# A change to a kernel

A Trainium2 kernel in raw Bass. Each change is traced through the code before it is run; then its result is given, and at the end why.

## The inputs

From the reference program:

~~~python
D_MODEL = 1024
BATCH = 1
SEQ = 512
DEPTH = 1
DEC_BATCH = 8
DEC_SEQ = 4
PAST_LEN = 512
PAGE_SIZE = 128
ATTN_W = D_MODEL // 2
POOL_W = D_MODEL - ATTN_W
HEAD_DIM = 64
QK_HEAD = 2 * HEAD_DIM
VAL_DIM = 2 * HEAD_DIM
N_HEADS = ATTN_W // VAL_DIM
QK_W = N_HEADS * QK_HEAD
POOL_WINDOWS = (2, 4, 8, 16)
N_POOL_GROUPS = len(POOL_WINDOWS)
POOL_GROUP_W = POOL_W // N_POOL_GROUPS
POOL_BUF = max(POOL_WINDOWS) - 1
IN_W = POOL_W + 2 * QK_W + N_HEADS * VAL_DIM
MIX_W = POOL_W + N_HEADS * VAL_DIM
N_EXPERTS = 32
TOP_K = 4
D_FF = D_MODEL
SWIGLU_LIMIT = 7.0
SWIGLU_ALPHA = 1.702
EXPERT_BLOCK = 128
Q_BLOCK = 128
RMS_EPS = 1e-6
NEG_INF = -1e30
kernel_name = 'hymba_pool_diffattn_moe_step'
_drawn_inputs = setup_inputs
def setup_inputs(seed: int = 0) -> dict:
    key = jax.random.key(seed)
    ks = jax.random.split(key, 26)
    f32 = jnp.float32
    n_pages = PAST_LEN // PAGE_SIZE
    n_used = DEC_BATCH * n_pages
    n_phys = n_used + max(1, n_used // 4)
    def nrm(k, shape, s):
        return jax.random.normal(k, shape, f32) * s
    page_table = jax.random.permutation(ks[5], n_phys)[:n_used].reshape(DEC_BATCH, n_pages).astype(jnp.int32)
    return {
        'x_prompt': nrm(ks[0], (BATCH, SEQ, D_MODEL), 1.0),
        'x_sample': nrm(ks[1], (DEC_BATCH, DEC_SEQ, D_MODEL), 1.0),
        'state_pool': nrm(ks[2], (DEPTH, DEC_BATCH, POOL_BUF, POOL_W), 1.0),
        'cache_k': nrm(ks[3], (DEPTH, n_phys, PAGE_SIZE, N_HEADS, QK_HEAD), 1.0),
        'cache_v': nrm(ks[4], (DEPTH, n_phys, PAGE_SIZE, N_HEADS, VAL_DIM), 1.0),
        'page_table': page_table,
        'norm1_g': 1.0 + nrm(ks[6], (DEPTH, D_MODEL), 0.02),
        'w_in': nrm(ks[7], (DEPTH, D_MODEL, IN_W), D_MODEL ** -0.5),
        'pool_w': nrm(ks[8], (DEPTH, N_POOL_GROUPS, POOL_GROUP_W, POOL_GROUP_W), POOL_GROUP_W ** -0.5),
        'pool_scale': 1.0 + nrm(ks[9], (DEPTH, POOL_W), 0.1),
        'lambda_q1': nrm(ks[10], (DEPTH, HEAD_DIM), 0.1),
        'lambda_k1': nrm(ks[11], (DEPTH, HEAD_DIM), 0.1),
        'lambda_q2': nrm(ks[12], (DEPTH, HEAD_DIM), 0.1),
        'lambda_k2': nrm(ks[13], (DEPTH, HEAD_DIM), 0.1),
        'subln_g': 1.0 + nrm(ks[14], (DEPTH, VAL_DIM), 0.02),
        'w_out': nrm(ks[15], (DEPTH, MIX_W, D_MODEL), MIX_W ** -0.5),
        'norm2_g': 1.0 + nrm(ks[16], (DEPTH, D_MODEL), 0.02),
        'router_w': nrm(ks[17], (DEPTH, D_MODEL, N_EXPERTS), D_MODEL ** -0.5),
        'router_b': nrm(ks[18], (DEPTH, N_EXPERTS), 0.01),
        'w1': nrm(ks[19], (DEPTH, N_EXPERTS, D_MODEL, 2 * D_FF), D_MODEL ** -0.5),
        'b1': nrm(ks[20], (DEPTH, N_EXPERTS, 2 * D_FF), 0.01),
        'w2': nrm(ks[21], (DEPTH, N_EXPERTS, D_FF, D_MODEL), D_FF ** -0.5),
        'b2': nrm(ks[22], (DEPTH, N_EXPERTS, D_MODEL), 0.01),
        'normf_g': 1.0 + nrm(ks[23], (D_MODEL,), 0.02),
    }
def setup_inputs(seed=0):
    import zlib
    import numpy as np
    out = dict(_drawn_inputs(seed))
    spreads = {}
    factors = {'lambda_q1': 3.948, 'b1': 8.0, 'b2': 8.0, 'normf_g': 2.903}
    for name, (base, spread) in spreads.items():
        noise = np.random.default_rng([zlib.crc32(name.encode()), seed]).standard_normal(out[name].shape)
        drawn = base * np.exp(spread * noise) if base else spread * noise
        out[name] = jnp.asarray(drawn.astype(out[name].dtype))
    for name, factor in factors.items():
        out[name] = (out[name] * factor).astype(out[name].dtype)
    return out
~~~

## The kernel

This version passes the check below. Parts that the changes do not touch are left out, as marked.

~~~python
from contextlib import ExitStack
import numpy as np
import concourse.bass as bass
from concourse import mybir
ALU = mybir.AluOpType
ACT = mybir.ActivationFunctionType
F32 = mybir.dt.float32
F32R = mybir.dt.float32r
I32 = mybir.dt.int32
U32 = mybir.dt.uint32
AX = mybir.AxisListType.X
P = 128
D = 1024
SEQ = 512
NB = 8
NS = 4
NTOK = SEQ + NB * NS
TILES = [(0, 128), (128, 128), (256, 128), (384, 128), (512, 32)]
NT = len(TILES)
H = 4
HD = 64
# ... lines 22 to 27 left out
KT = D // P
# ... lines 29 to 33 left out
SLOPES = [2.0 ** (-8.0 * (h + 1) / H) for h in range(H)]
MASKED = 1e34
RAW, RING = 4, 4
CH = 2048
# ... lines 38 to 40 left out
TABLE = NE + 3
SPARE = NE + 2
UNUSED = 65536.0
A_V, A_QT, A_KT, A_DIST = 0, 2560, 4736, 6912
# ... lines 45 to 51 stand in the diff
A_RT, A_TRI, A_CUM = 5376, 5888, 10240
A_LAM, A_GSUB = 12864, 13120
ARENA = 13312
SLOT_H = (0, 1, 3, 4, 2)
# ... lines 56 to 110 left out
def build(nc, a):
# ... lines 112 to 117 left out
    with ExitStack() as ctx:
        def sb(name, shape, dt=F32):
            return ctx.enter_context(nc.sbuf_tensor(name, shape, dt))
        def sem(name):
            return ctx.enter_context(nc.semaphore(name))
        raw = sb("raw", [P, RAW, CH])
# ... lines 124 to 132 left out
        st = sb("stats", [P, 64])
# ... lines 134 to 149 left out
        ps = ctx.enter_context(nc.psum_tensor("ps", [P, 8, 512], F32))
        def A(at, *shape):
            n = int(np.prod(shape))
            v = ar[:, at:at + n]
            if len(shape) == 2:
                v = v.rearrange("p (a b) -> p a b", a=shape[0])
            if len(shape) == 3:
                v = v.rearrange("p (a b c) -> p a b c", a=shape[0], b=shape[1])
            return v
        ident = cst[:, C_ID:C_ID + P]
        lamv, gsub = A(A_LAM, 4 * HD), A(A_GSUB, P)
        slots = A(6784, P)
        rbias, lgt, sel, oh4, kv4 = A(A_RT, NE), A(A_RT + 32, NE), A(A_RT + 64, NT, NE), A(A_RT + 224, 4, NE), A(A_RT + 352, 4, NE)
        before = A(A_CUM, NT + 1, NE)
        tri, ones = A(A_TRI, P), A(A_TRI + P, P)
        iota = cst[:, C_IOTA:C_IOTA + 640]
        v_nat, q_t, k_t = A(A_V, NT, 512), A(A_QT, H, NTOK), A(A_KT, H, NTOK)
        dist, dist_s = A(A_DIST, 512), A(A_DIST + 512, 576)
        k_nat, u_smp = A(A_KN, NT, 512), A(A_US, 512)
        u_nat = raw[:, 3, :].rearrange("p (t n) -> p t n", t=4)
        band = A(A_BAND, 4, 3, P)
        sband = A(A_BAND + 1536, 4, 2, 32)
        x_buf = raw[:, 1, :].rearrange("p (a n) -> p a n", a=2)
        xn, g1 = [raw[:, 2, 0:D], A(A_XN, D)], raw[:, 2, D:2 * D]
# ... lines 174 to 184 stand in the diff
        g2, h2_t, rw = A(A_G2, D), A(A_H2T, 2, D), A(A_RW, KT, NE)
        h2 = raw[:, 3, :].rearrange("p (a n) -> p a n", a=2)
        sq1, sq2 = A(A_SQ1, D), A(A_SQ2, D)
# ... lines 188 to 193 stand in the diff
            return src.rearrange("p h (b x) -> p h b x", x=32)[:, :, :, 0:NS]
        x_hi, x_lo = t_hi[:, :, 0:P], t_lo[:, :, 0:P]
        act_hi, act_lo = t_hi[:, :, P:2 * P], t_lo[:, :, P:2 * P]
        neglam = st[:, 0:1]
        s_x = [sem(f"x_loaded{i}") for i in range(2)]
        s_cst = sem("constants_loaded")
        s_g1 = sem("g1_loaded")
        s_late = sem("pool_inputs_loaded")
        s_raw = [sem(f"raw_loaded{i}") for i in range(RAW)]
        s_hi, s_lo = sem("hi_done"), sem("lo_done")
        s_pad, s_ss, s_rt, s_xn, s_tp = sem("pads_zeroed"), sem("squares_summed"), sem("root_done"), sem("xn_done"), sem("xn_transposed")
        s_th, s_tl = sem("xt_hi_done"), sem("xt_lo_done")
        s_dve, s_act_c, s_pool_c = sem("dve_chain"), sem("act_chain"), sem("pool_chain")
        s_bh, s_lam, s_lame = sem("bias_rounded"), sem("lambda_dots"), sem("lambda_exps")
        s_z, s_ze = sem("z_unit_done"), sem("z_unit_out")
        s_kt, s_kte = sem("k_transposed"), sem("kt_out")
        s_d, s_de, s_po, s_ph, s_pl = sem("pool_diff"), sem("pool_diff_out"), sem("pool_lin"), sem("pool_hi"), sem("pool_lo")
        s_sc, s_sb, s_mx, s_e = sem("scores_done"), sem("scores_biased"), sem("max_done"), sem("exp_done")
        s_a, s_atr, s_ate, s_pv = sem("weights_done"), sem("weights_transposed"), sem("weights_t_out"), sem("pv_done")
        s_os, s_or, s_on, s_ot, s_oh_, s_ol = (sem(n) for n in ("o_squares", "o_root", "o_normed", "o_transposed", "o_hi", "o_lo"))
        s_pg = [sem(f"pages_loaded{i}") for i in range(3)]
        s_qb, s_kp, s_kc, s_sss = sem("q_blocks"), sem("pages_used"), sem("page_t_out"), sem("sample_scores")
        s_smx, s_se, s_sa, s_ptr, s_pe = (sem(n) for n in ("sample_max", "sample_exp", "sample_weights", "sample_wt", "sample_wt_out"))
# ... lines 217 to 222 stand in the diff
        s_bs = sem("bias_selector")
        s_pc = sem("chunk_multiplied")
        s_g, s_s, s_l, s_t, s_ac = sem("glu_clamped"), sem("sigmoid_done"), sem("lin_clamped"), sem("gated"), sem("act_done")
        s_at, s_ah, s_al = sem("act_transposed"), sem("act_hi_done"), sem("act_lo_done")
        s_ye, s_sca = sem("y_out"), sem("rows_scattered")
# ... lines 228 to 234 stand in the diff
            return PRO + W1C + PER * (m - 1)
        def second(m):
            return PRO + W1C + PER * m + W1C
        EXTRA = PRO + PER * NE
        assert EXTRA % RAW == 0 and EXTRA % RING == 0 and PRO % RAW == 0
        def slot_count(g, off):
            return g * 2, off
        class Chunks:
# ... lines 243 to 246 left out
            def slot(self, j):
                return (self.base + j) % RING
# ... lines 249 to 266 left out
        def _(sp):
# ... lines 268 to 273 left out
            def load_pro(g):
# ... lines 275 to 277 left out
                sp.dma_start(raw[:, 0, :].rearrange("p (k n) -> p k n", k=KT), src).then_inc(s_raw[0], 16)
            load_x(0)
            sp.dma_start(g1, a["norm1_g"].to_broadcast([P, D])).then_inc(s_g1, 16)
# ... lines 281 to 287 left out
            for half in range(2):
                rows = slice(NE * half, NE * half + NE)
                sp.dma_start(ar[rows, 0:2 * D], a["b1"][0]).then_inc(s_cst, 16)
                sp.dma_start(ar[rows, 2 * D:3 * D], a["b2"][0]).then_inc(s_cst, 16)
            for i, n in enumerate(("lambda_q1", "lambda_k1", "lambda_q2", "lambda_k2")):
                sp.dma_start(lamv[:, i * HD:(i + 1) * HD], a[n].to_broadcast([P, HD])).then_inc(s_cst, 16)
# ... lines 294 to 300 left out
            sp.wait_ge(s_xn, NT)
# ... lines 302 to 307 left out
            def load_pages(cache, b, s):
                if s == 0:
                    sp.wait_ge(s_lo, PRO)
                if s == 1:
                    sp.wait_ge(s_po, 4)
                if s >= 3:
                    sp.wait_ge(s_kp, H * (s - 2))
# ... lines 315 to 321 left out
            def load_expert(ck, j, e, k, second_half):
                if second_half:
                    src = a["w2"][0][bass.ds(e, 1), 256 * k:256 * k + 256, :].rearrange("a (k p) n -> p (a k) n", p=P)
                    dst = raw[:, ck.raw_slot(j), :].rearrange("p (k n) -> p k n", k=2)
                else:
                    src = a["w1"][0][bass.ds(e, 1), P * k:P * k + P, :].rearrange("a p n -> (a p) n")
                    dst = raw[:, ck.raw_slot(j), :]
                return sp.dma_start(dst, src).then_inc(s_raw[ck.raw_slot(j)], 16)
            start = Chunks(PRO, 0)
            for j in range(W1C):
                if j == 0:
                    sp.wait_ge(s_kp, 2 * NB * H)
                if j == 3:
                    sp.wait_ge(s_h2t, NT)
                    sp.wait_ge(s_h2d, 16 * NT)
# ... lines 337 to 366 left out
            sp.dma_start(raw[:, 3, 0:D], a["normf_g"].rearrange("(a n) -> a n", a=1).to_broadcast([P, D])).then_inc(s_gf, 16)
            y_rows = y_dram.rearrange("(t k) d -> t (k d)", k=TOPK)
            for t, (r, n) in enumerate(TILES):
                sp.dma_start(choices[t][0:n, :], y_rows[r:r + n, :]).then_inc(s_fy[t], 16)
            y_out = [(a["y_prompt"].rearrange("b t d -> (b t) d"), 128 * t) for t in range(4)] + [(a["y_sample"].rearrange("b t d -> (b t) d"), 0)]
# ... lines 372 to 378 stand in the diff
        def _(pool):
            pool.memset(t_hi[:, :, NTOK:640].bitcast(F32), 0.0)
            pool.memset(t_lo[:, :, NTOK:640].bitcast(F32), 0.0)
# ... lines 382 to 385 left out
            pool.dma_start(a["new_pool_prompt"][0, 0], u_nat[P - BUF:P, 3, :]).then_inc(s_ust, 16)
            pool.dma_start(a["new_pool_sample"][0, :, BUF - NS:BUF, :], u_smp[0:32, :]).then_inc(s_ust, 16)
            pool.dma_start(a["new_pool_sample"][0, :, 0:BUF - NS, :], a["state_pool"][0, :, NS:BUF, :]).then_inc(s_outp, 16)
            def store(nat, prompt, sample):
                pool.dma_start(a[prompt][0, 0].rearrange("(t p) h d -> p t (h d)", p=P), nat[:, 0:4, :]).then_inc(s_outp, 16)
                pool.dma_start(a[sample][0].rearrange("b t h d -> (b t) (h d)"), nat[0:32, 4, :]).then_inc(s_outp, 16)
            pool.wait_ge(s_ze, LAST_UNIT[5])
# ... lines 393 to 404 stand in the diff
                pool.dma_start(h_res[0:n, SLOT_H[t], :], src[r:r + n, :]).then_inc(signal, 16)
            reload_x(0, s_xr[0])
            reload_x(1, s_xr[0])
            pool.wait_ge(s_qb, 2)
            pool.wait_ge(s_sss, NB * H)
            reload_x(2, s_xr[1])
            reload_x(3, s_xr[1])
            pool.dma_start(g2, a["norm2_g"].to_broadcast([P, D])).then_inc(s_late2, 16)
# ... lines 413 to 415 left out
            pool.wait_ge(s_kp, 2 * NB * H)
            reload_x(4, s_xr[2])
            for t, (r, n) in enumerate(TILES):
# ... lines 419 to 422 left out
            pool.wait_ge(s_lge, NT)
            pool.wait_ge(s_tab, 3)
            pool.wait_ge(s_h2d, 16 * NT)
            def alone():
                pool.sem_inc(s_carry, 1)
            def make_onehot(m, column, rows, chain):
# ... lines 429 to 435 left out
                for t in range(NT):
                    last = pool.tensor_scalar(onehot[:, t, :], rows, rank_c[:, t:t + 1], None, ALU.is_equal)
                last.then_inc(s_ohd, 1)
# ... lines 439 to 450 left out
            def gated(m, half):
# ... lines 452 to 456 left out
                pool.tensor_tensor(tmp[:, cols], glu[:, cols], sig[:, cols], ALU.mult).then_inc(s_t, 1)
# ... lines 458 to 460 left out
                pool.tensor_tensor(act[:, cols], tmp[:, cols], lin[:, cols], ALU.mult).then_inc(s_ac, 1)
# ... lines 462 to 492 left out
            def further(e, r, i):
# ... lines 494 to 499 left out
                for half in range(2):
                    gated(i + NE, half)
                scatter(i + NE, SPARE, chain + 3)
# ... lines 503 to 508 stand in the diff
                n = TILES[t][1]
                act_e.wait_ge(s_gm, t + 1)
                act_e.activation(gate[0:n, t, :], top[0:n, 0:4], ACT.Exp, bias=st[0:n, 44:45], accum_out=st[0:n, 45:46]).then_inc(s_ge, 1)
            def split_hi(slot_raw, slot, loaded):
                act_e.wait_ge(s_raw[slot_raw], loaded)
                act_e.activation(hi[:, slot, :], raw[:, slot_raw, :], ACT.Copy).then_inc(s_hi, 1)
            def pro_hi(g):
                if g >= RING:
                    act_e.wait_ge(s_z, LAST_UNIT[g - RING])
                split_hi(0, g % RING, 16 * (g + 1))
            def norm1_sums(t):
                n = TILES[t][1]
                act_e.wait_ge(s_x[t % 2], 16 * (t // 2 + 1))
                act_e.activation(sq1[0:n, :], x_buf[0:n, t % 2, :], ACT.Square, accum_out=st[0:n, 2 + t:3 + t]).then_inc(s_ss, 1)
                act_e.wait_ge(s_ss, t + 1)
                act_e.activation(st[0:n, 8 + t:9 + t], st[0:n, 2 + t:3 + t], ACT.Sqrt, scale=1.0 / D, bias=eps[0:n]).then_inc(s_rt, 1)
            act_e.wait_ge(s_g1, 32)
            norm1_sums(0)
            for t, (_, n) in enumerate(TILES):
                if t + 1 < NT:
                    norm1_sums(t + 1)
                act_e.wait_ge(s_tp, t + 1)
                if t == 0:
                    act_e.wait_ge(s_pad, 1)
                src = ps[:, 2 * (t % 2):2 * (t % 2) + 2, :].rearrange("p b (k c) -> p (b k) c", c=P)[:, :, 0:n]
# ... lines 534 to 542 stand in the diff
            for i, (c, kind, t, part) in enumerate(UNITS):
# ... lines 544 to 550 stand in the diff
                    h = 2 * (c - 2) + t
                    n = NTOK // 2
                    act_e.activation(q_t[:, h, n * part:n * part + n], ps[:, bank, 0:n], ACT.Copy, scale=HD ** -0.5).then_inc(s_ze, 1)
                else:
                    n = TILES[t][1]
                    col = 256 * (c % 2)
                    dst = {"u": u_nat, "k": k_nat, "v": v_nat}[kind]
                    dst = u_smp[0:n, col:col + 256] if kind == "u" and t == 4 else dst[0:n, t, col:col + 256]
                    act_e.activation(dst, ps[0:n, bank, 0:256], ACT.Copy).then_inc(s_ze, 1)
                if i + 1 in LAST_UNIT:
                    pro_hi(LAST_UNIT.index(i + 1) + RING)
            def pool_diff(g):
                act_e.wait_ge(s_d, g + 1)
                if g >= 2:
                    act_e.wait_ge(s_po, g - 1)
                act_e.activation(d_t[g % 2][:, 0:512], ps[:, 2 * (g % 2), :], ACT.Copy)
                act_e.activation(d_t[g % 2][:, 512:544], ps[:, 2 * (g % 2) + 1, 0:32], ACT.Copy).then_inc(s_de, 1)
            def pool_hi(g):
                act_e.wait_ge(s_po, g + 1)
                b = 4 + 2 * (g % 2)
                act_e.activation(t_hi[:, g, 0:512], ps[:, b, :], ACT.Copy, scale=psc[:, g:g + 1])
                act_e.activation(t_hi[:, g, 512:544], ps[:, b + 1, 0:32], ACT.Copy, scale=psc[:, g:g + 1]).then_inc(s_ph, 1)
# ... lines 573 to 578 left out
            def o_root(i, n):
                act_e.wait_ge(s_os, i + 1)
                act_e.activation(st[0:n, 28:32], st[0:n, 28:32], ACT.Sqrt, scale=1.0 / P, bias=eps[0:n]).then_inc(s_or, 1)
            def o_hi(i):
                act_e.wait_ge(s_ot, i + 1)
                src = ps[:, 7, :].rearrange("p (h c) -> p h c", c=P)
                if i < 4:
                    act_e.activation(t_hi[:, 4:8, P * i:P * i + P], src, ACT.Copy).then_inc(s_oh_, 1)
                else:
                    act_e.activation(sample_cols(t_hi, i - 4), every_32(src), ACT.Copy).then_inc(s_oh_, 1)
            def weights_t(i):
# ... lines 590 to 593 left out
                act_e.activation(at_sb[:, i % 2, 0:nk], ps[:, 4 + i % 2, 0:nk], ACT.Copy).then_inc(s_ate, 1)
            for i in range(17):
                if i < 16:
                    nk = P * (i // 4 + 1)
                    act_e.wait_ge(s_mx, i + 1)
                    for c in range(2):
                        w = pr[:, 2 * (i % 2) + c, 0:nk]
                        e = act_e.activation(w, w, ACT.Exp, bias=st[:, 20 + 2 * (i % 2) + c:21 + 2 * (i % 2) + c],
                                             accum_out=st[:, 24 + 2 * (i % 2) + c:25 + 2 * (i % 2) + c])
                    e.then_inc(s_e, 1)
                if i >= 1:
                    weights_t(i - 1)
                    if i >= 6 and i % 4 == 2:
# ... lines 607 to 622 stand in the diff
            start = Chunks(PRO, 0)
            def norm2_sums(t):
                n = TILES[t][1]
                act_e.wait_ge(s_he, 4 * t + 4)
                act_e.activation(sq2[0:n, :], h_res[0:n, SLOT_H[t], :], ACT.Square, accum_out=st[0:n, 36 + t:37 + t]).then_inc(s_n2, 1)
                act_e.wait_ge(s_n2, t + 1)
                act_e.activation(st[0:n, 36 + t:37 + t], st[0:n, 36 + t:37 + t], ACT.Sqrt, scale=1.0 / D, bias=eps[0:n]).then_inc(s_r2, 1)
            def h2_out(t):
                n = TILES[t][1]
# ... lines 632 to 635 left out
                act_e.activation(h2_t[:, t % 2, :].rearrange("p (k c) -> p k c", c=P)[:, :, 0:n], src, ACT.Copy).then_inc(s_h2e, 1)
# ... lines 637 to 655 left out
            def expert_hi(ck, j):
                act_e.wait_ge(s_pc, ck.number(j) - PRO - RING + 1)
                split_hi(ck.raw_slot(j), ck.slot(j), ck.loaded(j))
            def rows_hi(m, src_sem, done, dst):
                act_e.wait_ge(src_sem, m + 1)
                src = ps[:, 6:8, :].rearrange("p b (k c) -> p (b k) c", c=P)
                act_e.activation(dst, src, ACT.Copy).then_inc(done, 1)
            def selector(dst, e):
                return act_e.activation(dst[:], cst[0:2 * NE, bass.ds(C_EYE + e, 1)].to_broadcast([2 * NE, P]), ACT.Copy)
            def sigmoid(m, half):
# ... lines 666 to 669 left out
                act_e.activation(sig[:, cols], glu[:, cols], ACT.Sigmoid, scale=ALPHA).then_inc(s_s, 1)
            def y_out(m, done):
# ... lines 672 to 674 left out
                act_e.activation(y_sb, ps[:, 4:6, :].rearrange("p b n -> p (b n)"), ACT.Copy).then_inc(s_ye, 1)
# ... lines 676 to 716 left out
            def further(e, r, i):
# ... lines 718 to 725 left out
                rows_hi(i + NE, s_at, s_ah, act_hi)
                for j in range(W1C, PER):
                    expert_hi(ck, j)
                y_out(i + NE, ck.number(PER) - PRO)
# ... lines 730 to 740 stand in the diff
            def link(ins):
                chain[0] += 1
                ins.then_inc(s_dve, 1)
                v.wait_ge(s_dve, chain[0])
            def split_lo(slot_raw, slot, hi_done):
                v.wait_ge(s_hi, hi_done)
                v.tensor_tensor(lo[:, slot, :], raw[:, slot_raw, :], hi[:, slot, :].bitcast(F32), ALU.subtract).then_inc(s_lo, 1)
            def pro_lo(g):
                split_lo(0, g % RING, g + 1)
            def norm1_rows(t):
                n = TILES[t][1]
                v.wait_ge(s_rt, t + 1)
                link(v.reciprocal(st[0:n, 2 + t:3 + t], st[0:n, 8 + t:9 + t]))
                if t >= 2:
                    v.wait_ge(s_tp, t - 1)
                v.scalar_tensor_tensor(out=xn[t % 2][0:n, :], in0=x_buf[0:n, t % 2, :], scalar=st[0:n, 2 + t:3 + t], in1=g1[0:n, :],
                                       op0=ALU.mult, op1=ALU.mult).then_inc(s_xn, 1)
            v.wait_ge(s_g1, 32)
            norm1_rows(0)
            for t, (_, n) in enumerate(TILES):
                if t + 1 < NT:
# ... lines 762 to 765 left out
                if t in (0, 3):
                    pro_lo(t // 3)
            pro_lo(2)
            pro_lo(3)
            v.wait_ge(s_cst, 16 * 13)
            v.wait_ge(s_bh, 1)
            v.scalar_tensor_tensor(out=bias_r[:], in0=bias_r[:].bitcast(F32), scalar=cst[0:2 * NE, C_NEGM:C_NEGM + 1],
                                   in1=ar[0:2 * NE, 0:3 * D], op0=ALU.mult, op1=ALU.add).then_inc(s_bh, 1)
# ... lines 774 to 779 stand in the diff
            link(v.tensor_scalar(st[:, 18:19], cst[:, C_M1:C_M1 + 1], neglam, cst[:, C_M0:C_M0 + 1], ALU.mult, ALU.add))
            link(v.tensor_scalar(gsub, gsub, 1.0 - LAMBDA_INIT, None, ALU.mult))
            def k_out(hp):
                v.wait_ge(s_kt, hp + 1)
                for hh in range(2):
# ... lines 785 to 791 stand in the diff
            k_out(1)
            pro_lo(11)
            for g in range(4):
                v.wait_ge(s_ph, g + 1)
                b = 4 + 2 * (g % 2)
                v.scalar_tensor_tensor(out=t_lo[:, g, 0:512], in0=ps[:, b, :], scalar=psc[:, g:g + 1],
                                       in1=t_hi[:, g, 0:512].bitcast(F32), op0=ALU.mult, op1=ALU.subtract)
                v.scalar_tensor_tensor(out=t_lo[:, g, 512:544], in0=ps[:, b + 1, 0:32], scalar=psc[:, g:g + 1],
                                       in1=t_hi[:, g, 512:544].bitcast(F32), op0=ALU.mult, op1=ALU.subtract).then_inc(s_pl, 1)
            def o_norm(i, n):
# ... lines 802 to 807 left out
                v.tensor_reduce(st[0:n, 28:32], o_sq[0:n].rearrange("p (h c) -> p h c", c=P), AX, ALU.add).then_inc(s_os, 1)
# ... lines 809 to 811 left out
                v.tensor_tensor(ov, ov, gsub[0:n].unsqueeze(1).to_broadcast([n, 4, P]), ALU.mult).then_inc(s_on, 1)
            def o_lo(i):
                v.wait_ge(s_oh_, i + 1)
                src = ps[:, 7, :].rearrange("p (h c) -> p h c", c=P)
                if i < 4:
                    v.tensor_tensor(t_lo[:, 4:8, P * i:P * i + P], src, t_hi[:, 4:8, P * i:P * i + P].bitcast(F32), ALU.subtract).then_inc(s_ol, 1)
                else:
                    v.tensor_tensor(sample_cols(t_lo, i - 4), every_32(src), sample_cols(t_hi, i - 4).bitcast(F32), ALU.subtract).then_inc(s_ol, 1)
            def bias_max(i):
# ... lines 821 to 824 left out
                for c in range(2):
                    e = v.scalar_tensor_tensor(out=pr[:, p2 + c, 0:nk], in0=dist[:, 384 - P * qt:384 - P * qt + nk], scalar=-SLOPES[h],
                                               in1=ps[:, p2 + c, 0:nk], op0=ALU.mult, op1=ALU.add)
                e.then_inc(s_sb, 1)
                v.wait_ge(s_sb, i + 1)
                v.tensor_reduce(st[:, 20 + p2:22 + p2], pr[:, p2:p2 + 2, 0:nk], AX, ALU.max, negate=True).then_inc(s_mx, 1)
            def weights(i):
# ... lines 832 to 834 left out
                link(v.reciprocal(st[:, 24 + p2:26 + p2], st[:, 24 + p2:26 + p2]))
                link(v.tensor_tensor(st[:, 25 + p2:26 + p2], st[:, 25 + p2:26 + p2], neglam, ALU.mult))
                if i >= 2:
                    v.wait_ge(s_atr, i - 1)
                link(v.tensor_scalar(aa[:, i % 2, 0:nk], pr[:, p2, 0:nk], st[:, 24 + p2:25 + p2], None, ALU.mult))
                v.scalar_tensor_tensor(out=aa[:, i % 2, 0:nk], in0=pr[:, p2 + 1, 0:nk], scalar=st[:, 25 + p2:26 + p2],
                                       in1=aa[:, i % 2, 0:nk], op0=ALU.mult, op1=ALU.add).then_inc(s_a, 1)
                v.wait_ge(s_a, i + 1)
            v.wait_ge(s_outp, 16 * 5)
            v.wait_ge(s_ust, 32)
            bias_max(0)
            for i in range(16):
                if i + 1 < 16:
                    bias_max(i + 1)
                weights(i)
                if i % 4 == 0 and i >= 4:
                    v.wait_ge(s_pv, i)
                    o_norm(i // 4 - 1, P)
                if i % 4 == 2 and i >= 6:
                    o_lo(i // 4 - 1)
# ... lines 855 to 867 stand in the diff
                                       in1=ps[:, 4 + t, :], op0=ALU.mult, op1=ALU.add)
                link(v.scalar_tensor_tensor(out=s_smp[:, t, 512:544], in0=dist_s[:, 512 + 32 * t:544 + 32 * t], scalar=cst[:, C_SLOPE:C_SLOPE + 1],
                                            in1=ps[:, 3 + 3 * t, 0:32], op0=ALU.mult, op1=ALU.add))
                v.tensor_reduce(st[:, 32 + t:33 + t], s_smp[:, t, :], AX, ALU.max, negate=True).then_inc(s_smx, 1)
                v.wait_ge(s_se, t + 1)
                link(v.reciprocal(st[:, 34 + t:35 + t], st[:, 34 + t:35 + t]))
                link(v.tensor_tensor(st[:, 34 + t:35 + t], st[:, 34 + t:35 + t], st[:, 18:19], ALU.mult))
# ... lines 875 to 880 stand in the diff
                wn = ps[0:32, 2 + 3 * t, 0:P].rearrange("p (x c q) -> p x c q", c=2, q=NS)
                pn = p_t[0:32, t, 4, :].rearrange("p (x q) -> p x q", q=NS)
                link(v.tensor_copy(pn, wn[:, :, 0, :]))
                for k in range(4):
                    v.tensor_tensor(p_t[:, t, k, :].rearrange("p (x q) -> p x q", q=NS), p_t[:, t, k, :].rearrange("p (x q) -> p x q", q=NS), w[:, k, :, 1, :], ALU.add)
                v.tensor_tensor(pn, pn, wn[:, :, 1, :], ALU.add).then_inc(s_pe, 1)
            def residual(t, chunks=range(4)):
                n = TILES[t][1]
                v.wait_ge(s_xr[t // 2], 16 if t == 4 else 32)
                for c in chunks:
                    i = 4 * t + c
                    v.wait_ge(s_w, i + 1)
                    dst = h_res[0:n, SLOT_H[t], 256 * c:256 * c + 256]
                    v.tensor_tensor(dst, ps[0:n, 3 + i % 2, 0:256], dst, ALU.add).then_inc(s_he, 1)
            def norm2(t):
# ... lines 896 to 901 left out
                v.scalar_tensor_tensor(out=h2[0:n, t % 2, :], in0=h_res[0:n, SLOT_H[t], :], scalar=st[0:n, 36 + t:37 + t], in1=g2[0:n, :],
                                       op0=ALU.mult, op1=ALU.mult).then_inc(s_h2, 1)
            def choose(t):
# ... lines 905 to 911 left out
                v.tensor_scalar(st[0:n, 44:45], top[0:n, 0:1], -1.0, None, ALU.mult).then_inc(s_gm, 1)
# ... lines 913 to 925 left out
                v.tensor_scalar(gate[0:n, t, :], gate[0:n, t, :], st[0:n, 46:47], None, ALU.mult).then_inc(s_sel, 1)
# ... lines 927 to 930 left out
            v.wait_ge(s_kp, NB * H + 4 * H)
# ... lines 932 to 942 left out
            v.wait_ge(s_kp, 2 * NB * H)
# ... lines 944 to 961 left out
            v.tensor_copy(cnt[0:1, 0:NE], ps[0:1, 0, NT * NE:(NT + 1) * NE]).then_inc(s_tab, 1)
# ... lines 963 to 967 left out
            def indices(m, column, link_at):
                v.wait_ge(s_ix, m + 1)
                v.tensor_scalar(unused[:], ps[:, 6, 0:2], 0.0, UNUSED, ALU.is_equal, ALU.mult).then_inc(s_dve, 1)
# ... lines 971 to 973 left out
            def rows_lo(m, hi_sem, done, dst, dst_hi):
                v.wait_ge(hi_sem, m + 1)
                src = ps[:, 6:8, :].rearrange("p b (k c) -> p (b k) c", c=P)
                v.tensor_tensor(dst, src, dst_hi.bitcast(F32), ALU.subtract).then_inc(done, 1)
# ... lines 978 to 1023 left out
            def further(e, r, i):
# ... lines 1025 to 1030 left out
                    clamp(i + NE, half, ck.number(W1C) - PRO)
                rows_lo(i + NE, s_ah, s_al, act_lo, act_hi)
                for j in range(W1C, PER):
                    expert_lo(ck, j)
# ... lines 1035 to 1056 stand in the diff
            def x_transposed(t):
                n = TILES[t][1]
                pe.wait_ge(s_xn, t + 1)
                if t >= 2:
                    pe.wait_ge(s_tl, t - 1)
                for k in range(KT):
                    last = pe.transpose(ps[:, 2 * (t % 2) + k // 4, P * (k % 4):P * (k % 4) + n], xn[t % 2][0:n, P * k:P * k + P], ident[0:n, 0:n])
                last.then_inc(s_tp, 1)
            def three(out, lhs, rhs, start, stop):
                for q, (l, r) in enumerate(((lhs[0], rhs[0]), (lhs[0], rhs[1]), (lhs[1], rhs[0]))):
                    last = pe.matmul(out, l, r, start=start and q == 0, stop=stop and q == 2)
                return last
            def k_transposes(hp):
# ... lines 1070 to 1072 left out
                for hh in range(2):
# ... lines 1074 to 1076 left out
                    last = pe.transpose(ps[:, 2 * hh + 1, 0:32], k_nat[0:32, 4, cols], ident[0:32, 0:32])
                last.then_inc(s_kt, 1)
# ... lines 1079 to 1081 left out
            for i, (c, kind, t, part) in enumerate(UNITS):
# ... lines 1083 to 1089 left out
                for k in range(KT):
                    if kind == "q":
                        n = NTOK // 2
                        last = three(ps[:, bank, 0:n], [y[:, k, P * t:P * t + P] for y in w],
                                     [y[:, k, n * part:n * part + n] for y in (t_hi, t_lo)], k == 0, k == KT - 1)
                    else:
                        last = three(ps[:, bank, 0:256], [y[:, k, P * t:P * t + P] for y in (t_hi, t_lo)],
                                     [y[:, k, :] for y in w], k == 0, k == KT - 1)
                last.then_inc(s_z, 1)
# ... lines 1099 to 1116 left out
            def linear(g):
# ... lines 1118 to 1122 left out
                pe.matmul(ps[:, b + 1, 0:32], pw[:, g, :], d_t[g % 2][:, 512:544], start=True, stop=True).then_inc(s_po, 1)
# ... lines 1124 to 1131 left out
            def scores(i):
                qt, h = i // 4, i % 4
                nk = P * (qt + 1)
                if i >= 2:
                    pe.wait_ge(s_sb, i - 1)
                for c in range(2):
                    rows = slice(HD * c, HD * c + HD)
                    last = pe.matmul(ps[:, 2 * (i % 2) + c, 0:nk], q_t[rows, h, P * qt:P * qt + P], k_t[rows, h, 0:nk], start=True, stop=True)
                last.then_inc(s_sc, 1)
            def o_transposes(i, n):
                pe.wait_ge(s_on, i + 1)
                if i:
                    pe.wait_ge(s_ol, i)
                for h in range(H):
                    last = pe.transpose(ps[:, 7, P * h:P * h + n], o_nat[0:n, P * h:P * h + P], ident[0:n, 0:n])
                last.then_inc(s_ot, 1)
# ... lines 1148 to 1150 left out
            for i in range(17):
                if i < 16:
# ... lines 1153 to 1155 left out
                    if i >= 2:
                        pe.wait_ge(s_ate, i - 1)
                    for k in range(i // 4 + 1):
                        last = pe.transpose(ps[:, 4 + i % 2, P * k:P * k + P], aa[:, i % 2, P * k:P * k + P], ident)
                    last.then_inc(s_atr, 1)
                if i >= 1:
                    qt, h = (i - 1) // 4, (i - 1) % 4
                    if h == 0 and qt:
                        o_transposes(qt - 1, P)
                    pe.wait_ge(s_ate, i)
# ... lines 1166 to 1172 stand in the diff
                    pe.wait_ge(s_pg[b % 3], 64 * (b // 3 + 1))
                if m >= 3:
                    pe.wait_ge(s_kc, m - 2)
                for k in range(PAGES):
# ... lines 1177 to 1191 stand in the diff
            def sample_transposes(t):
                pe.wait_ge(s_sa, t + 1)
                pe.wait_ge(s_kc, NB * H)
                for k in range(PAGES):
                    pe.transpose(ps[:, t, P * k:P * k + P], s_smp[:, t, P * k:P * k + P], ident)
                pe.transpose(ps[0:32, 2 + 3 * t, 0:P], s_smp[:, t, 512:544], ident).then_inc(s_ptr, 1)
            def sample_values(b):
# ... lines 1199 to 1203 left out
                for h in range(H):
                    x = 5 * 64 * t + NS * (H * (b % 4) + h)
                    rows = slice(32 * (b % 4), 32 * (b % 4) + 32)
# ... lines 1207 to 1212 left out
            def out_product(t, chunks=range(4)):
                pe.wait_ge(s_ol, t + 1 if t < 4 else 6)
                for c in chunks:
# ... lines 1216 to 1221 left out
                    for k in range(KT):
                        last = three(ps[:, 3 + i % 2, 0:256], [y[:, k, P * t:P * t + P] for y in (t_hi, t_lo)],
                                     [y[:, k, :] for y in w], k == 0, k == KT - 1)
                    last.then_inc(s_w, 1)
            def h2_transposes(t):
# ... lines 1227 to 1230 left out
                for k in range(KT):
                    last = pe.transpose(ps[:, k // 4, P * (k % 4):P * (k % 4) + n], h2[0:n, t % 2, P * k:P * k + P], ident[0:n, 0:n])
                last.then_inc(s_h2t, 1)
            def router(t):
# ... lines 1235 to 1239 left out
                for k in range(KT):
                    last = pe.matmul(ps[0:n, 2 + 3 * (t % 2), 0:NE], hv[:, k, 0:n], rw[:, k, :], start=k == 0, stop=k == KT - 1)
                last.then_inc(s_lg, 1)
# ... lines 1243 to 1267 left out
            pe.wait_ge(s_sel, NT)
            pe.matmul(ps[:, 0, 0:(NT + 1) * NE], ones, before.rearrange("p t e -> p (t e)"), start=True, stop=False)
            last = pe.matmul(ps[:, 0, 0:NT * NE], tri, sel.rearrange("p t e -> p (t e)"), start=False, stop=True)
            last.then_inc(s_rk, 1)
            pe.wait_ge(s_tab, 3)
            def index_product(m):
                pe.wait_ge(s_ohd, m + 1)
                for t in range(NT):
                    last = pe.matmul(ps[:, 6, 0:2], onehot[:, t, :], vals_c[:, t, :], start=t == 0, stop=t == NT - 1)
                last.then_inc(s_ix, 1)
            def row_transposes(src, wait, value, done):
                pe.wait_ge(wait, value)
                for k in range(KT):
                    last = pe.transpose(ps[:, 6 + k // 4, P * (k % 4):P * (k % 4) + P], src[:, P * k:P * k + P], ident)
                last.then_inc(done, 1)
# ... lines 1283 to 1288 left out
            def expert_chunk(ck, j, lhs, k, banks, first_k, bias):
# ... lines 1290 to 1292 left out
                for kk in range(tiles):
                    row = tiles * k + kk
                    for q, (l, r) in enumerate(((0, hi), (0, lo), (1, hi))):
                        for b in range(banks):
                            at = 512 * (banks * kk + b)
                            last = pe.matmul(ps[:, base_bank + b, :], lhs[l][:, row, :], r[:, ck.slot(j), at:at + 512],
                                             start=first_k and kk == 0 and q == 0, stop=False)
                if bias is not None:
                    pick, col = bias
                    for b in range(banks):
                        last = pe.matmul(ps[:, base_bank + b, :], pick[:], bias_r[:, col + 512 * b:col + 512 * b + 512], start=False, stop=True)
                last.then_inc(s_pc, 1)
# ... lines 1305 to 1390 left out
~~~

## The check

Each version is built for the chip and then run in the instruction-level simulator with its race detector on. The run must end, and the outputs must be finite and agree with the reference within bounds. A version can fail by a data race, a semaphore race, a deadlock, NaN or inf, wrong values, a read of memory that it has not written, or a refusal by the build. The simulator fills memory that was never written with NaN and refuses most reads of bytes that still belong to an earlier tile. The race detector takes semaphore waits and drains, with what follows from them, as order. Queue order serves between TensorE's matmuls and transposes, except in the row-tile case below; on another engine it does not order a compute instruction's write after an earlier compute instruction's read, whatever the distance. It also counts as data races, when nothing orders them, two engines on one PSUM bank and 32-partition quadrant, reads included; two matmuls from different row tiles of one tiling mode into one bank and quadrant; and two Pool instructions in which different Q7 cores both read or both write the same 16 partitions, the cores being counted from each operand's start partition. A wait on an engine's compute instruction covers its earlier compute instructions. Most reads of SBUF or PSUM bytes last written under another tensor's name are refused, padding included.

## Change 1, to the kernel above

~~~diff
--- before.py
+++ after.py
@@ -45,7 +45,7 @@
 A_KN, A_BAND, A_US = 8000, 10560, 12352
 A_XN, A_SQ1 = 8000, 9024
 A_P, A_A, A_AT, A_ON, A_SQ = 8000, 10048, 11072, 12096, 12608
-A_QB, A_S, A_PT = 9216, 10240, 11328
+A_S, A_PT = 10240, 11328
 A_H, A_XG, A_OH = 0, 5120, 6144
 A_ACT, A_G, A_SIG, A_L, A_Y, A_TMP = 7168, 8192, 9216, 10240, 11264, 12288
 A_G2, A_H2T, A_SQ2, A_RW = 8192, 6144, 9216, 5120
@@ -174,11 +174,11 @@
         state, pw = raw[:, 1, 0:512], raw[:, 1, 512:1024].rearrange("p (g n) -> p g n", g=4)
         d_t = [raw[:, 1, 1024:1568], raw[:, 2, 0:544]]
         page = raw[:, 0:3, :].rearrange("p s (a n) -> p (s a) n", a=4)
-        kt_s = raw[:, 3, 0:1536].rearrange("p (a n) -> p a n", a=3)
+        kt_s, q_blk = raw[:, 3, 0:1024].rearrange("p (a n) -> p a n", a=2), raw[:, 3, 1024:2048].rearrange("p (a n) -> p a n", a=32)
         pr = A(A_P, 4, 512)
         aa, at_sb = A(A_A, 2, 512), A(A_AT, 2, 512)
         o_nat, o_sq = A(A_ON, 512), A(A_SQ, 512)
-        q_blk, s_smp, p_t = A(A_QB, 32, 32), A(A_S, 2, 544), A(A_PT, 2, 5, 64)
+        s_smp, p_t = A(A_S, 2, 544), A(A_PT, 2, 5, 64)
         p_cols = A(A_PT, 2 * 5 * 64 + 32)
         h_res, xg, onehot = A(A_H, NT, D), A(A_XG, D), A(A_OH, NT, P)
         act, glu, sig, lin, y_sb, tmp = (A(v, D) for v in (A_ACT, A_G, A_SIG, A_L, A_Y, A_TMP))
@@ -188,6 +188,8 @@
         eps = cst[:, C_EPS:C_EPS + 1]
         choices = [A(A_XG, 4 * D), A(A_XG + 4 * D, 4 * D)]
         choices += [y[:, i:i + 2, :].rearrange("p s n -> p (s n)").bitcast(F32) for y, i in ((hi, 0), (hi, 2), (lo, 0))]
+        def y_fin(t):
+            return raw[:, t // 2, D * (t % 2):D * (t % 2) + D]
         def sample_cols(y, t):
             return y[:, 4:8, 512 + 16 * t:528 + 16 * t].rearrange("p h (b q) -> p h b q", q=NS)
         def every_32(src):
@@ -217,6 +219,7 @@
         s_xr, s_w, s_he = [sem(f"x_reloaded{i}") for i in range(3)], sem("w_out_unit"), sem("h_unit")
         s_n2, s_r2, s_h2, s_h2d, s_h2t, s_h2e, s_lg, s_lge = (sem(n) for n in ("n2_squares", "n2_root", "h2_done", "h2_stored", "h2_transposed", "h2t_out", "router_done", "logits_out"))
         s_gm, s_ge, s_sel, s_rk, s_tab = sem("gate_max"), sem("gate_exp"), sem("selected"), sem("ranks"), sem("tables_done")
+        s_pcz = sem("p_columns_zeroed")
         s_late2 = sem("router_inputs_loaded")
         s_ohd, s_ix, s_ixe, s_gat = sem("onehot_done"), sem("index_product"), sem("index_out"), sem("rows_gathered")
         s_xt, s_xh, s_xl = sem("rows_transposed"), sem("rows_hi"), sem("rows_lo")
@@ -228,7 +231,7 @@
         s_fy = [sem(f"choices_loaded{i}") for i in range(NT)]
         s_gf, s_fs, s_fr, s_fo = sem("gf_loaded"), sem("final_squares"), sem("final_root"), sem("final_done")
         s_out, s_outp, s_ust = sem("outputs_stored"), sem("caches_stored"), sem("u_stored")
-        s_fc = sem("final_chain")
+        s_fc, s_fk, s_fn = sem("final_reciprocal"), sem("gated_sum_chain"), sem("final_normalised")
         s_carry = sem("carries_waits")
         block = ctx.enter_context(nc.Block())
         def first(m):
@@ -372,7 +375,7 @@
             for t, (r, n) in enumerate(TILES):
                 sp.wait_ge(s_fo, t + 1)
                 dst, o = y_out[t]
-                sp.dma_start(dst[o:o + n, :], raw[0:n, t // 2, D * (t % 2):D * (t % 2) + D]).then_inc(s_out, 16)
+                sp.dma_start(dst[o:o + n, :], y_fin(t)[0:n, :]).then_inc(s_out, 16)
             sp.wait_ge(s_out, 16 * NT)
             sp.wait_ge(s_outp, 16 * 5)
         @block.gpsimd
@@ -393,12 +396,21 @@
             store(k_nat, "new_k_prompt", "new_k_sample")
             pool.wait_ge(s_ze, LAST_UNIT[7])
             store(v_nat, "new_v_prompt", "new_v_sample")
+            pool.wait_ge(s_ust, 32)
+            pool.wait_ge(s_po, 4)
+            pool.memset(q_blk, 0.0).then_inc(s_qb, 1)
+            pool.wait_ge(s_qb, 1)
+            for h in range(H):
+                for c in range(2):
+                    rows = slice(HD * c, HD * c + HD)
+                    dst = q_blk.rearrange("p (b h) n -> p b h n", h=H)[rows, :, h, 8 * h + 4 * c:8 * h + 4 * c + 4]
+                    last = pool.tensor_copy(dst, q_t[rows, h, 512:544].rearrange("p (b q) -> p b q", q=NS))
+            last.then_inc(s_qb, 1)
             pool.wait_ge(s_a, 16)
             pool.wait_ge(s_pv, 16)
             pool.wait_ge(s_ate, 16)
             pool.wait_ge(s_outp, 16 * 5)
-            pool.memset(p_cols, 0.0)
-            pool.memset(q_blk, 0.0).then_inc(s_qb, 1)
+            pool.memset(p_cols, 0.0).then_inc(s_pcz, 1)
             def reload_x(t, signal):
                 src, r = x_in[t]
                 n = TILES[t][1]
@@ -503,6 +515,10 @@
                 pool.wait_ge(s_sca, i * 16 + 16 * (NE + 1))
                 pool.sem_inc(s_carry, 1)
             further_blocks(pool, further)
+            pool.wait_ge(s_gf, 16)
+            for t, (_, n) in enumerate(TILES):
+                pool.wait_ge(s_fn, t + 1)
+                pool.tensor_tensor(y_fin(t)[0:n, :], y_fin(t)[0:n, :], raw[0:n, 3, 0:D], ALU.mult).then_inc(s_fo, 1)
         @block.scalar
         def _(act_e):
             def gate_exp(t):
@@ -534,9 +550,10 @@
                 act_e.activation(t_hi[:, :, P * t:P * t + n], src, ACT.Copy).then_inc(s_th, 1)
                 if t in (0, 3):
                     pro_hi(t // 3)
-            def biases_and_lambda():
+            def biases():
                 act_e.wait_ge(s_cst, 16 * 13)
                 act_e.activation(bias_r[:], ar[0:2 * NE, 0:3 * D], ACT.Copy).then_inc(s_bh, 1)
+            def lambda_exps():
                 act_e.wait_ge(s_lam, 1)
                 act_e.activation(st[:, 16:18], st[:, 14:16], ACT.Exp).then_inc(s_lame, 1)
                 act_e.wait_ge(s_bh, 2)
@@ -544,7 +561,9 @@
                 if i in (1, 3):
                     pro_hi(2 + i // 2)
                 if i == NT + 1:
-                    biases_and_lambda()
+                    biases()
+                if i == 2 * NT:
+                    lambda_exps()
                 act_e.wait_ge(s_z, i + 1)
                 bank = 4 + i % 4
                 if kind == "q":
@@ -607,16 +626,17 @@
                         o_hi(i // 4 - 1)
                     if i % 4 == 0:
                         o_root(i // 4 - 1, P)
-            o_hi(3)
             act_e.wait_ge(s_ust, 32)
             def sample_exp(t):
                 act_e.wait_ge(s_smx, t + 1)
                 act_e.activation(s_smp[:, t, :], s_smp[:, t, :], ACT.Exp, bias=st[:, 32 + t:33 + t], accum_out=st[:, 34 + t:35 + t]).then_inc(s_se, 1)
             for m in range(NB * H):
                 act_e.wait_ge(s_kp, m + 1)
-                if m >= 3:
-                    act_e.wait_ge(s_sss, m - 2)
-                act_e.activation(kt_s[:, m % 3, :], ps[:, m % 3, :], ACT.Copy).then_inc(s_kc, 1)
+                if m >= 2:
+                    act_e.wait_ge(s_sss, m - 1)
+                act_e.activation(kt_s[:, m % 2, :], ps[:, m % 3, :], ACT.Copy).then_inc(s_kc, 1)
+                if m == 5:
+                    o_hi(3)
                 if m == 20:
                     sample_exp(0)
             sample_exp(1)
@@ -730,11 +750,18 @@
                 act_e.wait_ge(s_sca, i * 16 + 16 * (NE + 1))
                 act_e.sem_inc(s_carry, 1)
             further_blocks(act_e, further)
+            def normalised(t):
+                n = TILES[t][1]
+                act_e.wait_ge(s_fc, t + 1)
+                act_e.activation(y_fin(t)[0:n, :], h_res[0:n, SLOT_H[t], :], ACT.Copy, scale=st[0:n, 50 + t:51 + t]).then_inc(s_fn, 1)
             for t, (_, n) in enumerate(TILES):
                 act_e.wait_ge(s_fs, t + 1)
                 act_e.activation(raw[0:n, 3, D:2 * D], h_res[0:n, SLOT_H[t], :], ACT.Square, accum_out=st[0:n, 50 + t:51 + t]).then_inc(s_fr, 1)
                 act_e.wait_ge(s_fr, 2 * t + 1)
                 act_e.activation(st[0:n, 50 + t:51 + t], st[0:n, 50 + t:51 + t], ACT.Sqrt, scale=1.0 / D, bias=eps[0:n]).then_inc(s_fr, 1)
+                if t >= 1:
+                    normalised(t - 1)
+            normalised(NT - 1)
         @block.vector
         def _(v):
             chain = [0]
@@ -774,6 +801,7 @@
             lv = lamv.rearrange("p (a b n) -> p a b n", a=2, b=2)
             link(v.tensor_tensor(lv[:, :, 0, :], lv[:, :, 0, :], lv[:, :, 1, :], ALU.mult))
             v.tensor_reduce(st[:, 14:16], lv[:, :, 0, :], AX, ALU.add).then_inc(s_lam, 1)
+            pro_lo(4)
             v.wait_ge(s_lame, 1)
             link(v.tensor_tensor(neglam, st[:, 17:18], st[:, 16:17], ALU.subtract))
             link(v.tensor_scalar(neglam, neglam, LAMBDA_INIT, None, ALU.subtract))
@@ -785,7 +813,7 @@
                     v.tensor_copy(k_t[:, 2 * hp + hh, 0:512], ps[:, 2 * hh, :])
                     last = v.tensor_copy(k_t[:, 2 * hp + hh, 512:544], ps[:, 2 * hh + 1, 0:32])
                 last.then_inc(s_kte, 1)
-            for g in range(RING, 10):
+            for g in range(RING + 1, 10):
                 pro_lo(g)
             k_out(0)
             pro_lo(10)
@@ -855,13 +883,6 @@
             v.wait_ge(s_pv, 16)
             o_norm(3, P)
             o_lo(3)
-            v.wait_ge(s_qb, 1)
-            for h in range(H):
-                for c in range(2):
-                    rows = slice(HD * c, HD * c + HD)
-                    dst = q_blk.rearrange("p (b h) n -> p b h n", h=H)[rows, :, h, 8 * h + 4 * c:8 * h + 4 * c + 4]
-                    last = v.tensor_copy(dst, q_t[rows, h, 512:544].rearrange("p (b q) -> p b q", q=NS))
-            last.then_inc(s_qb, 1)
             def sample_softmax(t):
                 v.wait_ge(s_sss, 16 * (t + 1))
                 v.scalar_tensor_tensor(out=s_smp[:, t, 0:512], in0=dist_s[:, 0:512], scalar=cst[:, C_SLOPE:C_SLOPE + 1],
@@ -875,6 +896,7 @@
                 v.tensor_scalar(s_smp[:, t, :], s_smp[:, t, :], st[:, 34 + t:35 + t], None, ALU.mult).then_inc(s_sa, 1)
             def sample_weights(t):
                 v.wait_ge(s_ptr, t + 1)
+                v.wait_ge(s_pcz, 1)
                 w = ps[:, 0 + t, :].rearrange("p (k x c q) -> p k x c q", k=4, c=2, q=NS)
                 for k in range(4):
                     e = v.tensor_copy(p_t[:, t, k, :].rearrange("p (x q) -> p x q", q=NS), w[:, k, :, 0, :])
@@ -1035,22 +1057,23 @@
                 v.wait_ge(s_sca, i * 16 + 16 * (NE + 1))
                 v.sem_inc(s_carry, 1)
             further_blocks(v, further)
-            v.wait_ge(s_gf, 16)
-            for t, (_, n) in enumerate(TILES):
+            def gated_sum(t):
+                n = TILES[t][1]
                 v.wait_ge(s_fy[t], 16)
                 rows = choices[t].rearrange("p (k d) -> p k d", k=TOPK)
                 h = h_res[0:n, SLOT_H[t], :]
                 for k in range(TOPK):
                     e = v.scalar_tensor_tensor(out=h, in0=rows[0:n, k, :], scalar=gate[0:n, t, k:k + 1], in1=h, op0=ALU.mult, op1=ALU.add)
                     if k < TOPK - 1:
-                        e.then_inc(s_fc, 1)
-                        v.wait_ge(s_fc, 4 * t + k + 1)
+                        e.then_inc(s_fk, 1)
+                        v.wait_ge(s_fk, 3 * t + k + 1)
                 e.then_inc(s_fs, 1)
+            gated_sum(0)
+            for t, (_, n) in enumerate(TILES):
+                if t + 1 < NT:
+                    gated_sum(t + 1)
                 v.wait_ge(s_fr, 2 * t + 2)
                 v.reciprocal(st[0:n, 50 + t:51 + t], st[0:n, 50 + t:51 + t]).then_inc(s_fc, 1)
-                v.wait_ge(s_fc, 4 * t + 4)
-                v.scalar_tensor_tensor(out=raw[0:n, t // 2, D * (t % 2):D * (t % 2) + D], in0=h, scalar=st[0:n, 50 + t:51 + t],
-                                       in1=raw[0:n, 3, 0:D], op0=ALU.mult, op1=ALU.mult).then_inc(s_fo, 1)
         @block.tensor
         def _(pe):
             pe.wait_ge(s_g1, 32)
@@ -1166,7 +1189,6 @@
                     for k in range(qt + 1):
                         last = pe.matmul(ps[:, 6, P * h:P * h + P], at_sb[:, (i - 1) % 2, P * k:P * k + P], v_nat[:, k, P * h:P * h + P], start=k == 0, stop=k == qt)
                     last.then_inc(s_pv, 1)
-            o_transposes(3, P)
             def page_transposes(m):
                 b, h = m // H, m % H
                 if h == 0:
@@ -1177,15 +1199,18 @@
                     last = pe.transpose(ps[:, m % 3, P * k:P * k + P], page[:, PAGES * (b % 3) + k, P * h:P * h + P], ident)
                 last.then_inc(s_kp, 1)
             pe.wait_ge(s_qb, 2)
-            pe.wait_ge(s_ol, 4)
+            pe.wait_ge(s_sb, 16)
+            pe.wait_ge(s_ate, 16)
             page_transposes(0)
             for m in range(NB * H):
                 b, h = m // H, m % H
+                if m == 5:
+                    o_transposes(3, P)
                 if m + 1 < NB * H:
                     page_transposes(m + 1)
                 pe.wait_ge(s_kc, m + 1)
                 rows = slice(32 * (b % 4), 32 * (b % 4) + 32)
-                pe.matmul(ps[rows, 4 + b // 4, :], q_blk[:, m, :], kt_s[:, m % 3, :], start=h == 0, stop=h == H - 1,
+                pe.matmul(ps[rows, 4 + b // 4, :], q_blk[:, m, :], kt_s[:, m % 2, :], start=h == 0, stop=h == H - 1,
                           tile_position=(0, 32 * (b % 4)))
                 pe.matmul(ps[rows, 3 + 3 * (b // 4), 0:32], q_blk[:, m, :], k_t[:, h, 512:544], start=h == 0, stop=h == H - 1,
                           tile_position=(0, 32 * (b % 4))).then_inc(s_sss, 1)
~~~

### Trace

1. The hunks, in order.
- Arena constants: `A_QB` (9216) is dropped.
- Views: `kt_s` shrinks to `raw[:, 3, 0:1024]`, 2 slots; `q_blk` moves to `raw[:, 3, 1024:2048]`, shape [128, 32, 32].
- New `y_fin(t)`, new semaphores `s_pcz`, `s_fk`, `s_fn`; `s_fc` now counts reciprocals only.
- SP: the output store reads `y_fin(t)`, same bytes.
- Pool: memset and eight copies into `q_blk` come earlier, behind `s_ust` 32 and `s_po` 4; the `p_cols` memset raises `s_pcz`.
- Pool tail: multiply by `raw[:, 3, 0:D]`, raising `s_fo`.
- ACT: `biases()` at unit 6, `lambda_exps()` at unit 10.
- ACT: `o_hi(3)` moves to `m == 5`; `kt_s` uses `m % 2`.
- ACT tail: `normalised(t)`.
- DVE: `pro_lo(4)` precedes `wait_ge(s_lame, 1)`; the `q_blk` copies go; `sample_weights` waits on `s_pcz`; the tail is split.
- PE: `o_transposes(3, P)` moves to `m == 5`; `wait_ge(s_ol, 4)` is replaced by `s_sb` 16 and `s_ate` 16.

2. Is `raw[:, 3, 1024:2048]` free for the memset? It is tiles 2 and 3 of `u_nat`. The stores out of `u_nat` and `u_smp` raise `s_ust` by 16 each, and `pool.wait_ge(s_ust, 32)` covers both. TensorE's reads of `u_nat` are in left-out lines; `s_po` 4 comes from the last `linear(g)`, whose `d_t` input follows `s_d`, and a wait on an engine's compute instruction covers its earlier compute instructions. The name is `raw` throughout, so no other tensor's bytes are read. The next writer is expert chunk `j == 3`; SP waits `s_kp` 64 at `j == 0`, which TensorE raises after all score matmuls. That orders the overwrite after the last read.

3. The eight Pool copies into `q_blk`. `pool.wait_ge(s_qb, 1)` orders them after the memset. `q_t` is covered by `s_ze` at `LAST_UNIT[7]`, provided the q units (`c` 2 and 3) precede it, as `h = 2 * (c - 2) + t` implies. No wait stands between the copies.
- (h=0, c=0): partitions 0-63 of both operands, columns 0:4.
- (h=0, c=1): partitions 64-127, columns 4:8.
- (h=1, c=0): partitions 0-63, columns 8:12.
- (h=3, c=1): partitions 64-127, columns 28:32.
Written bytes are disjoint. The check also flags different Q7 cores reading or writing the same 16 partitions, with cores counted from each operand's start partition. For c=0, core k takes partitions 16k to 16k+15, k 0 to 3. For c=1, core k takes 64+16k onward. Partitions 0-15 always meet core 0, and partitions 64-79 always meet core 0. Copies of unlike c share no partition, and copies of like c share the mapping.

4. Neighbours of those copies on Pool. The memset of `q_blk` spans 128 partitions, so partitions 64-79 meet core 4 there and core 0 in the c=1 copies; the `s_qb` 1 wait separates them. The next instruction is `pool.memset(p_cols, 0.0)`, also 128 partitions: core 4 writes partitions 64-79. The waits before it are `s_a` 16, `s_pv` 16, `s_ate` 16 and `s_outp` 80. TensorE raises `s_pv` 16 before its `pe.wait_ge(s_qb, 2)`, and `s_a`, `s_ate` come earlier still, so none follows the copies. `pool.wait_ge(s_qb, 2)` stands later, after two `reload_x` calls. So the c=1 copies (core 0 writing 64-79) and this memset (core 4 writing 64-79) have no order. They write different tensors, `raw` and `ar`. The rule as stated names partitions, not bytes; whether it also requires overlapping bytes is not stated, and the Trainium skill, in "GPSIMD Engine Reference", warns only of a read of what another core wrote. This stays open.

5. PSUM after removing `pe.wait_ge(s_ol, 4)`. That wait implied all DVE prompt work and `o_hi(3)`.
- Banks 0-2, page transposes: the DVE readers are `bias_max`, closed by `s_sb` 16.
- Bank 3, m=0 onward: the same `s_sb` 16.
- Banks 4 and 5: `weights_t` reads, closed by `s_ate` 16.
- Bank 6, `3 + 3 * (b // 4)` from m=16: `o_norm(3, P)` is its last reader, in left-out lines, before `s_on`. `o_transposes(3, P)` at m=5 waits `s_on` 4, which precedes m=16.
- Bank 7: `o_transposes(3)` waits `s_ol` 3; `o_hi(3)` waits `s_ot` 4; `o_lo(3)` waits `s_oh_` 4. No score matmul touches bank 7.

6. Cycle at m=5? TensorE at m=5 needs `s_on` 4, which needs `o_root(3, P)`, issued on ACT at i=16 before the m loop. ACT at m=5 needs `s_kp` 6, raised by `page_transposes(5)` during TensorE's m=4, and `s_sss` 4, from m=3. It raises `s_kc` 6, then waits `s_ot` 4, already issued by TensorE ahead of `page_transposes(6)`. DVE reaches `sample_softmax(0)` after `o_lo(3)`, and ACT needs `s_smx` only at m=20. No cycle forms.

7. `kt_s` with two slots. m=0 and 1 write slots 0 and 1 after `act_e.wait_ge(s_ust, 32)` and `s_kp`. m=2 writes slot 0 after `s_sss` 1, raised after matmul 0 read it. m=17 waits 16 and overwrites the slot of m=15. m=31 waits 30, the reader being m=29. TensorE waits `s_kc` m+1 before each read; bank reuse keeps `s_kc` m-2.

8. `s_smp` (10240 onward) overlaps `aa`, `at_sb`; `sample_softmax` waits `s_sss` 16, after TensorE's prompt work. `p_cols` spans 11328 to 12000, below `o_nat` at 12096. `sample_weights` now waits `s_pcz` 1 before writing `p_t`, and TensorE's reads follow `s_pe`.

9. Lambda reorder. `bias_r` needs `s_bh` 1 from unit 6; DVE then raises `s_bh` 2 and `s_lam` 1 without waiting on ACT. `pro_lo(4)` needs `s_hi` 5, from `pro_hi(4)` after `LAST_UNIT[0]`. ACT at unit 10 then needs only `s_lam` and `s_bh` 2. The moved `wait_ge(s_bh, 2)` guards ACT writes over `ar[0:64, 0:3072]`, that is `v_nat` and `q_t`. `UNITS` is left out; `q` has `c` 2, and two u chunks of five tiles would fill units 0 to 9, which write `raw` and `u_smp`. On the printed lines no earlier write shows.

10. The tail. `s_fk` runs 1-3 for t=0, 7-9 for t=2, 13-15 for t=4, matching `3 * t + k + 1`. `s_fr`: ACT waits `2t+1` after each Square; the value 3 needs Square 1, which covers Sqrt 0, all increments from one engine. DVE: `gated_sum(t+1)` raises `s_fs` t+2, then waits `s_fr` 2t+2. ACT's `normalised(t-1)` waits `s_fc` t, raised after `s_fr` 2t, already issued. Pool waits `s_gf` 16 and `s_fn` t+1; SBUF operands only, start partition 0, 32 rows for t=4. Writes to `raw` slots 0-2 follow `s_fs`, hence the `s_fy` loads. Values: h times 1/rms, then the gain, the same product.

11. Weighing. Counts, banks and slots close, and no deadlock appears. One item is open: the unordered pair of step 4, which the rule by partitions would call a data race if bytes need not overlap; the bytes are disjoint and lie in different tensors, and a detector of accesses to the same memory is expected to let it through. The riskiest new accesses are the Pool copies into `q_blk`, closed by `pool.wait_ge(s_qb, 1)` before them and `pe.wait_ge(s_qb, 2)` after. The version is forecast to pass, with a data race on Pool as the likeliest alternative.

Verdict before the run: it passes the check (chance of passing: 60 in 100).

### Result

The version failed with a data race.

~~~text
RaceCondition: Serialization hazard (Pool instruction with Q7 core 0 writing SBUF partitions 64-79 then Pool instruction with Q7 core 4 writing SBUF partitions 64-79): the earlier instruction is Pool instruction #25 and engine Pool is only synchronized with Pool instructions through #17 when the current instruction issues; two Q7 cores both reading, or both writing, the same 16 SBUF partitions at the same time can corrupt data and hang the Pool engine (seen on trn2 hardware). Make the Pool engine wait for the earlier instruction's completion before it issues the current one.
Earlier instruction:
I-958 :  PL TensorCopy out=[dt.float32@raw_set+531580:[[8192, 64], [128, 8], [1, 4]]] in=[dt.float32@arena_set+856672:[[13312, 64], [1, 32]]]  update:S[q_blocks]++1
Current instruction:
I-963 :  PL Memset wait:S[caches_stored]>=80 out=[dt.float32@arena_set+11328:[[13312, 128], [1, 672]]] mode=Const constant=0  update:S[p_columns_zeroed]++1
~~~

## Trying a fix

Step 4 found this pair and left it open: I-958 is the last c=1 `q_blk` copy, I-963 the `p_cols` memset; cores 0 and 4 write partitions 64-79. The rule needs no shared bytes. Pool must wait for `s_qb` 2 before that memset; the printed wait is later.

~~~diff
--- before.py
+++ after.py
@@ -411,4 +411,5 @@
             pool.wait_ge(s_ate, 16)
             pool.wait_ge(s_outp, 16 * 5)
+            pool.wait_ge(s_qb, 2)
             pool.memset(p_cols, 0.0).then_inc(s_pcz, 1)
             def reload_x(t, signal):
~~~

The last copy raises `s_qb` to 2, and that wait covers the seven copies before it, so the memset and all later Pool work are ordered behind them. Both increments precede the wait on Pool, so no cycle can form and no count changes. The Pool tail starts at partition 0 throughout. The remaining risk is a second fault in the reordered prompt, sample or final parts that this stop hid; the trace found none there. Chance of passing: 86 in 100.

The patched version passed the check.

The run confirms that waiting for the copies before the `p_cols` memset clears the race; the patched version was not run on a chip. The patch cures the fault and keeps the copies on Pool. It gives up only the overlap of that memset, and of the two `reload_x` calls after it, with the copies. The later `pool.wait_ge(s_qb, 2)` is now redundant; moving it up would have served equally.

## Why change 1 failed

The check's rule decides: different Q7 cores both writing the same 16 partitions need an order, with cores counted from each operand's start partition. Before the change the copies ran on VectorE, and both Pool memsets started at partition 0, so the mapping was equal.

The message says this can corrupt data and hang Pool on trn2. The Trainium skill's "GPSIMD Engine Reference" states that consecutive Pool instructions are no barrier between cores.

The trace in hindsight. Step 4 found the pair and left it open; step 11 then dismissed it: "a detector of accesses to the same memory is expected to let it through". That reading was unchecked. The check's text names only "the same 16 partitions", beside the PSUM case of one bank and quadrant, which needs no shared bytes either. Nothing on Pool waited for the copies before the memset, so the pair should have decided the forecast.

Step 11 also called the copies closed by `pe.wait_ge(s_qb, 2)`, which holds back TensorE, not the next Pool instruction. Step 2 is false where it says "The next writer is expert chunk `j == 3`": `norm2` on VectorE first writes `h2`, which is `raw[:, 3, :]`, and SP waits for `s_h2t` and `s_h2d` at `j == 3` before that chunk is loaded. What orders `norm2` after the last read of `q_blk` rests on left-out lines; the patched run reported no race there. Step 2's claim that `s_kp` 64 follows all score matmuls rests partly on increments that are not printed. The counts in steps 7 and 10 hold.

To carry over. When a change puts on Pool an instruction whose operands start at another partition than those of other Pool instructions, work out which core serves each 16 partitions in it and in the Pool instructions before and after it. Where the cores differ, both instructions read or both write those partitions, and no wait or drain that covers the earlier instruction stands between them, the check reports a race even for different tensors.
